# Even-layer attention: the probabilities-times-V product moved to split hi/lo operands kept in the idle part of yT

A Trainium2 kernel in raw Bass, reviewed for correctness before it was run.

## The reference

~~~python
import math
import jax, jax.numpy as jnp
from jax import lax
import numpy as np
D_MODEL = 2048
BATCH = 1
SEQ = 256
DEPTH = 2
N_EVEN = (DEPTH + 1) // 2
N_ODD = DEPTH // 2
D_FF = 4 * D_MODEL
HEAD_DIM = 128
ROT_DIM = HEAD_DIM // 4
ROPE_THETA = 500000.0
D_RNN = D_MODEL // 2
RNN_BLOCKS = 16
RNN_BLOCK_W = D_RNN // RNN_BLOCKS
CONV_W = 4
RG_C = 8.0
H_DIL = (D_MODEL - D_RNN) // HEAD_DIM
D_DIL = H_DIL * HEAD_DIM
DIL_PATTERNS = ((128, 1), (512, 4), (2048, 16))
H_DIFF = D_MODEL // (2 * HEAD_DIM)
D_DIFF = H_DIFF * 2 * HEAD_DIM
EVEN_IN = 2 * D_RNN + 3 * D_DIL
ODD_IN = 3 * D_DIFF
BLK = 128
ALPHA = (2 * DEPTH) ** 0.25
BETA = (8 * DEPTH) ** -0.25
LN_EPS = 1e-5
RMS_EPS = 1e-5
NEG = -1e30
kernel_name = 'hybrid_rglru_dilated_diffattn_trunk'
def layer_norm(x, g, b):
    xf = x.astype(jnp.float32)
    mu = jnp.mean(xf, axis=-1, keepdims=True)
    var = jnp.mean(jnp.square(xf - mu), axis=-1, keepdims=True)
    y = (xf - mu) * lax.rsqrt(var + LN_EPS) * g.astype(jnp.float32) + b.astype(jnp.float32)
    return y.astype(x.dtype)
def rope_tables(positions):
    inv = ROPE_THETA ** (-jnp.arange(0, ROT_DIM, 2, dtype=jnp.float32) / ROT_DIM)
    ang = positions.astype(jnp.float32)[..., None] * inv
    return jnp.cos(ang), jnp.sin(ang)
def apply_rope(x, cos, sin):
    shape = cos.shape[:2] + (1,) * (x.ndim - 3) + (cos.shape[-1],)
    c, s = cos.reshape(shape), sin.reshape(shape)
    half = ROT_DIM // 2
    xr = x[..., :ROT_DIM].astype(jnp.float32)
    x1, x2 = xr[..., :half], xr[..., half:]
    rot = jnp.concatenate([x1 * c - x2 * s, x2 * c + x1 * s], axis=-1).astype(x.dtype)
    return jnp.concatenate([rot, x[..., ROT_DIM:]], axis=-1)
def causal_depthwise_conv(x, w, b):
    y = lax.conv_general_dilated(x, w[:, None, :], window_strides=(1,), padding=[(CONV_W - 1, 0)],
                                 dimension_numbers=('NWC', 'WIO', 'NWC'), feature_group_count=x.shape[-1])
    return y + b
def rg_lru(xc, ga_w, ga_b, gx_w, gx_b, lam):
    B, S, C = xc.shape
    xb = xc.reshape(B, S, RNN_BLOCKS, RNN_BLOCK_W)
    r = jax.nn.sigmoid(jnp.einsum('bsnc,ncd->bsnd', xb, ga_w).reshape(B, S, C) + ga_b)
    i = jax.nn.sigmoid(jnp.einsum('bsnc,ncd->bsnd', xb, gx_w).reshape(B, S, C) + gx_b)
    log_a = (-RG_C * r.astype(jnp.float32)) * jax.nn.softplus(-lam.astype(jnp.float32))
    a = jnp.exp(log_a)
    u = jnp.sqrt(-jnp.expm1(2.0 * log_a)) * (i * xc).astype(jnp.float32)
    def combine(c1, c2):
        a1, b1 = c1
        a2, b2 = c2
        return a1 * a2, a2 * b1 + b2
    _, h = lax.associative_scan(combine, (a, u), axis=1)
    return h.astype(xc.dtype)
def to_strided(t, d):
    B, S = t.shape[:2]
    rest = t.shape[2:]
    return jnp.swapaxes(t.reshape((B, S // d, d) + rest), 1, 2).reshape((B * d, S // d) + rest)
def from_strided(t, d, B):
    L = t.shape[1]
    rest = t.shape[2:]
    return jnp.swapaxes(t.reshape((B, d, L) + rest), 1, 2).reshape((B, L * d) + rest)
def banded_window_attention(q, k, v, win_keys):
    N, L, H, D = q.shape
    nb = -(-L // BLK)
    Lp = nb * BLK
    qb = jnp.pad(q, ((0, 0), (0, Lp - L), (0, 0), (0, 0))).reshape(N, nb, BLK, H, D)
    def kv_blocks(t):
        tp = jnp.pad(t, ((0, 0), (BLK, Lp - L), (0, 0), (0, 0))).reshape(N, nb + 1, BLK, H, D)
        return jnp.concatenate([tp[:, :-1], tp[:, 1:]], axis=2)
    kb, vb = kv_blocks(k), kv_blocks(v)
    s = jnp.einsum('nbqhd,nbkhd->nbhqk', qb, kb).astype(jnp.float32) * (D ** -0.5)
    qi = jnp.arange(BLK)[:, None]
    kj = jnp.arange(2 * BLK)[None, :]
    dist = qi + BLK - kj
    kpos = jnp.arange(nb)[:, None, None] * BLK - BLK + kj[None]
    valid = (dist >= 0) & (dist <= win_keys) & (kpos >= 0)
    s = jnp.where(valid[None, :, None], s, NEG)
    lse = jax.nn.logsumexp(s, axis=-1)
    p = jnp.exp(s - lse[..., None])
    o = jnp.einsum('nbhqk,nbkhd->nbqhd', p.astype(v.dtype), vb).reshape(N, Lp, H, D)[:, :L]
    lse = jnp.transpose(lse, (0, 1, 3, 2)).reshape(N, Lp, H)[:, :L]
    return o, lse
def dilated_window_attention(q, k, v):
    B = q.shape[0]
    outs, lses = [], []
    for window, dil in DIL_PATTERNS:
        o, lse = banded_window_attention(to_strided(q, dil), to_strided(k, dil), to_strided(v, dil), window // dil)
        outs.append(from_strided(o, dil, B))
        lses.append(from_strided(lse, dil, B))
    w = jax.nn.softmax(jnp.stack(lses, axis=0), axis=0)
    o = jnp.einsum('pbsh,pbshd->bshd', w, jnp.stack(outs, axis=0).astype(jnp.float32))
    return o.astype(q.dtype)
def even_mixer(x, cos, sin, w_in, conv_w, conv_b, ga_w, ga_b, gx_w, gx_b, rg_lam, w_out):
    B, S, _ = x.shape
    proj = x @ w_in
    a_gate, a_x, q, k, v = jnp.split(proj, [D_RNN, 2 * D_RNN, 2 * D_RNN + D_DIL, 2 * D_RNN + 2 * D_DIL], axis=-1)
    h = rg_lru(causal_depthwise_conv(a_x, conv_w, conv_b), ga_w, ga_b, gx_w, gx_b, rg_lam)
    ya = jax.nn.gelu(a_gate) * h
    q = apply_rope(q.reshape(B, S, H_DIL, HEAD_DIM), cos, sin)
    k = apply_rope(k.reshape(B, S, H_DIL, HEAD_DIM), cos, sin)
    v = v.reshape(B, S, H_DIL, HEAD_DIM)
    yb = dilated_window_attention(q, k, v).reshape(B, S, D_DIL)
    return jnp.concatenate([ya, yb], axis=-1) @ w_out
def causal_diff_attention(q, k, v, lam):
    B, S, H = q.shape[:3]
    nb = S // BLK
    qb = jnp.swapaxes(q.reshape(B, nb, BLK, H, 2, HEAD_DIM), 0, 1)
    kpos = jnp.arange(S)
    def one_block(args):
        qblk, start = args
        s = jnp.einsum('bqhmd,bkhmd->bmhqk', qblk, k).astype(jnp.float32) * (HEAD_DIM ** -0.5)
        qpos = start + jnp.arange(BLK)
        mask = kpos[None, :] <= qpos[:, None]
        p = jax.nn.softmax(jnp.where(mask, s, NEG), axis=-1)
        pd = p[:, 0] - lam * p[:, 1]
        return jnp.einsum('bhqk,bkhe->bqhe', pd.astype(v.dtype), v)
    o = lax.map(one_block, (qb, jnp.arange(nb) * BLK))
    return jnp.swapaxes(o, 0, 1).reshape(B, S, H, 2 * HEAD_DIM)
def odd_mixer(x, cos, sin, w_in, lq1, lk1, lq2, lk2, subln_g, w_out, lambda_init):
    B, S, _ = x.shape
    q, k, v = jnp.split(x @ w_in, 3, axis=-1)
    q = apply_rope(q.reshape(B, S, H_DIFF, 2, HEAD_DIM), cos, sin)
    k = apply_rope(k.reshape(B, S, H_DIFF, 2, HEAD_DIM), cos, sin)
    v = v.reshape(B, S, H_DIFF, 2 * HEAD_DIM)
    lam = (jnp.exp(jnp.sum(lq1.astype(jnp.float32) * lk1.astype(jnp.float32)))
           - jnp.exp(jnp.sum(lq2.astype(jnp.float32) * lk2.astype(jnp.float32))) + lambda_init)
    o = causal_diff_attention(q, k, v, lam).astype(jnp.float32)
    o = o * lax.rsqrt(jnp.mean(jnp.square(o), axis=-1, keepdims=True) + RMS_EPS) * subln_g.astype(jnp.float32)
    o = (o * (1.0 - lambda_init)).astype(x.dtype)
    return o.reshape(B, S, D_DIFF) @ w_out
def squared_relu_mlp(x, w1, w2):
    h = jax.nn.relu(x @ w1)
    return (h * h) @ w2
def setup_inputs(seed: int = 0) -> dict:
    key = jax.random.key(seed)
    ks = jax.random.split(key, 24)
    f32 = jnp.float32
    def nrm(k, shape, scale):
        return jax.random.normal(k, shape, f32) * scale
    u = jax.random.uniform(ks[9], (N_EVEN, D_RNN), f32, 0.9, 0.999)
    sg = u ** (1.0 / RG_C)
    rg_lambda = jnp.log(sg) - jnp.log1p(-sg)
    return {
        'x': nrm(ks[0], (BATCH, SEQ, D_MODEL), 1.0),
        'positions': jnp.broadcast_to(jnp.arange(SEQ, dtype=jnp.int32), (BATCH, SEQ)),
        'ev_w_in': nrm(ks[1], (N_EVEN, D_MODEL, EVEN_IN), D_MODEL ** -0.5),
        'ev_conv_w': nrm(ks[2], (N_EVEN, CONV_W, D_RNN), CONV_W ** -0.5),
        'ev_conv_b': nrm(ks[3], (N_EVEN, D_RNN), 0.01),
        'ev_gate_a_w': nrm(ks[4], (N_EVEN, RNN_BLOCKS, RNN_BLOCK_W, RNN_BLOCK_W), RNN_BLOCK_W ** -0.5),
        'ev_gate_a_b': nrm(ks[5], (N_EVEN, D_RNN), 0.01),
        'ev_gate_x_w': nrm(ks[6], (N_EVEN, RNN_BLOCKS, RNN_BLOCK_W, RNN_BLOCK_W), RNN_BLOCK_W ** -0.5),
        'ev_gate_x_b': nrm(ks[7], (N_EVEN, D_RNN), 0.01),
        'ev_rg_lambda': rg_lambda,
        'ev_w_out': nrm(ks[8], (N_EVEN, D_RNN + D_DIL, D_MODEL), (D_RNN + D_DIL) ** -0.5 * BETA),
        'od_w_in': nrm(ks[10], (N_ODD, D_MODEL, ODD_IN), D_MODEL ** -0.5),
        'od_lambda_q1': nrm(ks[11], (N_ODD, HEAD_DIM), 0.1),
        'od_lambda_k1': nrm(ks[12], (N_ODD, HEAD_DIM), 0.1),
        'od_lambda_q2': nrm(ks[13], (N_ODD, HEAD_DIM), 0.1),
        'od_lambda_k2': nrm(ks[14], (N_ODD, HEAD_DIM), 0.1),
        'od_subln_g': 1.0 + nrm(ks[15], (N_ODD, 2 * HEAD_DIM), 0.02),
        'od_w_out': nrm(ks[16], (N_ODD, D_DIFF, D_MODEL), D_DIFF ** -0.5 * BETA),
        'ln_mix_g': 1.0 + nrm(ks[17], (DEPTH, D_MODEL), 0.02),
        'ln_mix_b': nrm(ks[18], (DEPTH, D_MODEL), 0.01),
        'ln_mlp_g': 1.0 + nrm(ks[19], (DEPTH, D_MODEL), 0.02),
        'ln_mlp_b': nrm(ks[20], (DEPTH, D_MODEL), 0.01),
        'mlp_w1': nrm(ks[21], (DEPTH, D_MODEL, D_FF), D_MODEL ** -0.5),
        'mlp_w2': nrm(ks[22], (DEPTH, D_FF, D_MODEL), D_FF ** -0.5 * BETA),
    }
def reference(x, positions, ev_w_in, ev_conv_w, ev_conv_b, ev_gate_a_w, ev_gate_a_b, ev_gate_x_w,
              ev_gate_x_b, ev_rg_lambda, ev_w_out, od_w_in, od_lambda_q1, od_lambda_k1, od_lambda_q2,
              od_lambda_k2, od_subln_g, od_w_out, ln_mix_g, ln_mix_b, ln_mlp_g, ln_mlp_b, mlp_w1, mlp_w2):
    cos, sin = rope_tables(positions)
    for layer in range(DEPTH):
        p = layer // 2
        if layer % 2 == 0:
            mix = even_mixer(x, cos, sin, ev_w_in[p], ev_conv_w[p], ev_conv_b[p], ev_gate_a_w[p], ev_gate_a_b[p],
                             ev_gate_x_w[p], ev_gate_x_b[p], ev_rg_lambda[p], ev_w_out[p])
        else:
            lambda_init = 0.8 - 0.6 * math.exp(-0.3 * layer)
            mix = odd_mixer(x, cos, sin, od_w_in[p], od_lambda_q1[p], od_lambda_k1[p], od_lambda_q2[p],
                            od_lambda_k2[p], od_subln_g[p], od_w_out[p], lambda_init)
        x = layer_norm(ALPHA * x + mix, ln_mix_g[layer], ln_mix_b[layer])
        x = layer_norm(ALPHA * x + squared_relu_mlp(x, mlp_w1[layer], mlp_w2[layer]), ln_mlp_g[layer], ln_mlp_b[layer])
    return x
_drawn_inputs = setup_inputs
def setup_inputs(seed=0):
    import zlib
    import numpy as np
    out = dict(_drawn_inputs(seed))
    spreads = {}
    factors = {'ev_conv_b': 8.0,
     'ev_gate_a_b': 64.0,
     'ev_gate_x_b': 64.0,
     'od_lambda_q1': 3.934,
     'od_lambda_q2': 64.0,
     'od_lambda_k2': 64.0,
     'od_subln_g': 27.005,
     'ln_mix_b': 3.41,
     'ln_mlp_b': 3.488}
    for name, (base, spread) in spreads.items():
        noise = np.random.default_rng([zlib.crc32(name.encode()), seed]).standard_normal(out[name].shape)
        drawn = base * np.exp(spread * noise) if base else spread * noise
        out[name] = __import__('jax').numpy.asarray(drawn.astype(out[name].dtype))
    for name, factor in factors.items():
        out[name] = (out[name] * factor).astype(out[name].dtype)
    return out
~~~

## The kernel before

This version passed the check below.

Parts that the change does not touch are left out, as marked.

~~~python
from contextlib import ExitStack
import numpy as np
import concourse.bass as bass
from concourse import mybir
F32 = mybir.dt.float32
F32R = mybir.dt.float32r
I32 = mybir.dt.int32
ALU = mybir.AluOpType
ACT = mybir.ActivationFunctionType
AX = mybir.AxisListType
P = 128
S = 256
TOK = S // P
D = 2048
KT = D // P
D_FF = 4 * D
D_RNN = D // 2
FT_RNN = D_RNN // P
HD = 128
ROT = HD // 4
ROPE_THETA = 500000.0
H_DIL = 8
H_DIFF = 8
SCALE = float(HD) ** -0.5
ALPHA = float(4.0 ** 0.25)
EPS = 1e-5
NEG = -1e30
RG_C = 8.0
LAMBDA_INIT = 0.8 - 0.6 * float(np.exp(-0.3))
CK = 2
CN = 512
BLK = 8
PAIRS = BLK // 2
NRAW = 8
NSPL = 4
EVEN_IN_COLS = (4, 6, 8, 5, 7, 9, 2, 0, 3, 1)
B_EIN = 0
B_EOUT = B_EIN + len(EVEN_IN_COLS)
B_M0 = B_EOUT + D // CN
B_OIN = B_M0 + 2 * (D_FF // CN)
B_OOUT = B_OIN + 3 * (D // CN)
B_M1 = B_OOUT + D // CN
B_END = B_M1 + 2 * (D_FF // CN)
FB = D_FF // CN
GROUPS = D // CN
X_AT = (0, 8, 20, 32)
HALF_BANKS, FULL_BANKS = (4, 5, 0, 1, 6, 7, 4, 5), (0, 1, 6, 7)
N_NDVE = (0, 6, 12)
DVE_HALVES = (4, 2, 4)
LEAD_POS = (7, 9, 11, 12)
END_POS = (5, 6, 8, 10)
T_OIN = 8
T_OOUT = T_OIN + 2 * GROUPS
QUAD = 32
NQ = P // QUAD
PAIRED = FB // 2
UNITS = "SSOSOSSO"
KT_PAIR = (4, 5, 0, 6, 1, 7, 3, 2)
FIRST_UNITS = "OOOSOSSO"
KT_FIRST = (0, 1, 2, 4, 3, 5, 6, 7)
SUMMED, FIRST_SUMMED = ([u for u, kind in enumerate(units) if kind == "S"] for units in (UNITS, FIRST_UNITS))
NS, NS_FIRST = len(SUMMED), len(FIRST_SUMMED)
PAIR_BLOCKS = 4
PAIR_CHUNKS = PAIR_BLOCKS * BLK
DOWN = PAIR_CHUNKS // 2
NCELL = 12
N_FIRST = 4
N_LATER = NS - N_FIRST
KT_SUMMED = 2 * (BLK - NS)
SKIPS = (DOWN + 2, DOWN + 4, DOWN + 6, DOWN + 8, DOWN + 10, DOWN + 12)
WIDE_BANKS = (2, 0)
# ... lines 72 to 86 left out
RING_CELL, RING_PRIOR, RING_LAST = ring_plan()
JOIN = DOWN + 8
# ... lines 89 to 101 left out
FIRST_CELL, FIRST_PRIOR = first_plan()
FIRST = (FIRST_CELL, FIRST_PRIOR, FIRST_SUMMED, KT_FIRST)
LATER = (RING_CELL, RING_PRIOR, SUMMED, KT_PAIR)
LAST_PRIOR = {k: max(RING_LAST[k], RING_LAST[k + NSPL]) if k < NSPL else k - NSPL for k in range(2 * BLK)}
N_EOUT = 0
N_M0 = 3
N_OOUT = N_M0 + 4 * PAIRED - 1
# ... lines 109 to 114 left out
EVEN_OUT = out_order((4, 5, 6, 7, 0, 1), (2, 3))
ODD_OUT = out_order((0, 1, 2, 3, 4, 5), (6, 7))
EVEN_PAIRS = ((4, 5), (0, 1), (2, 3), (6, 7))
ODD_PAIRS = ((0, 1), (2, 3), (4, 5), (6, 7))
OWN_GROUP = 18
FIRST_LATER = 3
RG_AT = (58, 76)
SLOTS = ((19, 0), (43, 4))
FIN_DVE = ((0, 0, 768), (1, 0, 1024), (1, 1024, 1536))
FIN_POOL = ((0, 768, 1408), (0, 1408, D), (1, 1536, D))
LN_PIECES = ((0, 256), (256, 1024), (1024, D))
K_ID, K_EVEN, K_ODD, K_INV, K_SGN, K_EPS, K_W = 0, 128, 512, 896, 897, 898, 899
def constants():
# ... lines 128 to 136 left out
    c[:ROT, K_INV] = np.tile(inv.astype(np.float32), 2)
# ... lines 138 to 148 left out
def build(nc, x, positions, ev_w_in, ev_conv_w, ev_conv_b, ev_gate_a_w, ev_gate_a_b, ev_gate_x_w,
# ... lines 150 to 158 left out
    with ExitStack() as ctx:
        def sb(name, shape, dt=F32):
            return ctx.enter_context(nc.sbuf_tensor(name, shape, dt))
        def sem(name):
            return ctx.enter_context(nc.semaphore(name))
        ps = ctx.enter_context(nc.psum_tensor("ps", [P, 8, 512], F32))
# ... lines 165 to 169 left out
        with (nc.sbuf_tensor("raw", [P, NRAW, CK, CN], F32) as raw, nc.sbuf_tensor("late", [P, 2048], F32) as late,
              nc.sbuf_tensor("rg", [P, 6, 4, S], F32) as rg):
# ... lines 172 to 179 left out
        pT = sb("pT", [P, 3 * P])
        cst = sb("cst", [P, K_W])
        lnT = sb("lnT", [P, P])
        evT = sb("evT", [P, 64])
        rope = sb("rope", [P, 2, S])
        sub_g = sb("sub_g", [P, S])
        stats = sb("stats", [P, TOK, 4, 6])
        mv = sb("mv", [P, TOK, 2])
        tiny = sb("tiny", [P, 64])
        sp_k = sb("sp_k", [P, 4, FT_RNN])
        ident = cst[:, K_ID:K_ID + P]
        gain_bias = rg[:, 0:4].rearrange("p a b s -> p (a b s)").rearrange("p (g n) -> p g n", g=2)
        x_rnn, x_conv, gate_r, gate_i, rnn_t, gate_a = (rg[:, n] for n in range(6))
        gates_w = late[:].rearrange("p (g f d) -> p g f d", g=2, f=FT_RNN)
        probs = late[:, 0:6 * P].rearrange("p (h n) -> p h n", h=2)
        head_o = late[:, 6 * P:6 * P + TOK * S].rearrange("p (t n) -> p t n", t=TOK)
        ln_x = ks[:].rearrange("p a s -> p (a s)").rearrange("p (b n) -> p b n", b=2)
        gain_ps, bias_ps = (ps[:, 2 * n:2 * n + 2].rearrange("p b n -> p (b n)") for n in range(2))
        ln_half = ks[:].rearrange("p a s -> p (a s)").rearrange("p (b n) -> p b n", b=4)
        spare = [both[:, 8 + 4 * k:12 + 4 * k] for both in (xT, yT) for k in range(2)]
        spare_beside_hidden = [xT[:, 8:12], xT[:, 12:16], yT[:, 0:4], yT[:, 4:8]]
        hT, hT_last = yT[:, 0:8], yT[:, 8:16]
        turned_in = [b[:].rearrange("p a s -> p (a s)").rearrange("p (c t f i) -> p c t f i", c=NQ, t=TOK, i=QUAD)
                     for b in (cross, qs)]
        tiles_moved = ks[:].rearrange("p a s -> p (a s)").rearrange("p (t a f i) -> p t a f i", t=TOK, a=NQ, i=QUAD)
        squares_in = [b[:].rearrange("p a s -> p (a s)") for b in (vs, qs)]
        hidden_in = [b.rearrange("p (n f i) -> p f n i", f=4, i=QUAD) for b in squares_in]
        hi_cells = [w_hi[:].rearrange("p n k c -> p (n k c)"), w_lo[:].rearrange("p n k c -> p (n k c)"), more_hi[:]]
        rg_sums = rg[:, 4:6].rearrange("p a b s -> p (a b s)")
        late_sums = sm[:].rearrange("p a n -> p (a n)")[:, 0:4 * N_LATER * P]
        w_sums, w_sums_lo = [late[:], rg_sums], [late_lo[:], rg_lo[:]]
# ... lines 211 to 213 left out
        cells_hl = [xT[:, KT_SUMMED:KT:CK, h, P:S] for h in range(2)]
        prod_2_4, prod_1_3 = (b[:].rearrange("p a s -> p (a s)").rearrange("p (t n) -> p t n", t=TOK) for b in (qs, ks))
        ln_par, rnn_par = rg[:, 0, 0, 0:P], rg[0:64, 0, 1, 0:P]
        pos, ang, turns = (rg[0:ROT, 1, n] for n in range(3))
        lam_vec = rg[:, 2]
        std, rstd, shift = (tiny[:, 2 * n:2 * n + 2] for n in range(3))
        eps = cst[:, K_EPS:K_EPS + 1]
        neg_max = tiny[:, 8:12].rearrange("p (a b) -> p a b", a=2)
        sums = tiny[:, 12:16].rearrange("p (a b) -> p a b", a=2)
        r_sums = tiny[:, 16:20].rearrange("p (a b) -> p a b", a=2)
        ms, ms_std, ms_r = (tiny[:, 20 + 2 * n:22 + 2 * n] for n in range(3))
        dots, lam_e, neg_lam = tiny[:, 26:28], tiny[:, 28:30], tiny[:, 30:31]
        s_first = [sem(f"first_block_chunk_{n}_loaded") for n in range(BLK)]
        s_raw = [sem(f"raw_pair_{n}_loaded") for n in range(PAIRS)]
        s_hi, s_lo, s_used = sem("w_hi_made"), sem("w_lo_made"), sem("chunk_multiplied")
        s_half = sem("first_half_of_turned_block")
        s_cross, s_turned, s_roped = sem("cross_copied"), sem("turned_half_read"), sem("rotated")
        s_tok0, s_added = sem("last_chunk_token_tile_0"), sem("natural_added")
        s_v = sem("v_copied")
        s_id = sem("identity_loaded")
        s_x = [sem(f"x_loaded_{n}") for n in range(BLK)]
        s_cst, s_par, s_gw, s_gz, s_pos = (sem("masks_loaded"), sem("params_loaded"), sem("gate_w_loaded"),
                                    sem("gate_w_zeroed"), sem("positions_loaded"))
        s_lam, s_gb = sem("lambdas_loaded"), sem("gain_bias_loaded")
        s_parT, s_parC = sem("params_turned"), sem("params_copied")
        s_ang, s_sin, s_abs, s_eabs, s_dot, s_edot = (sem("angles"), sem("sines"), sem("abs_lambda"),
                                                      sem("exp_abs_lambda"), sem("lambda_dots"),
                                                      sem("lambda_exps"))
        s_nact, s_ndve = sem("normalised_by_scalar"), sem("normalised_by_vector")
        s_tr, s_lnx, s_xhi, s_xlo = (sem("x_tiles_turned"), sem("ln_applied"), sem("x_hi_made"),
                                     sem("x_lo_made"))
# ... lines 245 to 441 left out
        def _(act):
            def split_hi(blk, k):
# ... lines 444 to 447 left out
                if not isinstance(blk, int) or blk * BLK + k >= NSPL:
                    act.wait_ge(s_used, blk * BLK + (k + 1 - NSPL))
                nc.scalar.activation(flat(w_hi[:, k % NSPL]), flat(raw[:, k % NRAW]), ACT.Copy).then_inc(s_hi, 1)
            def lead_hi(blk, k, x_free):
                act.wait_ge(s_raw[k // 2], blk * 16)
# ... lines 453 to 455 left out
                else:
                    act.wait_ge(s_used, (blk - 1) * BLK + k + 1)
                    hi = flat(w_hi[:, k % NSPL])
                nc.scalar.activation(hi, flat(raw[:, k]), ACT.Copy).then_inc(s_hi, 1)
            def last_block_hi(last, x_free):
                lead_hi(last + 1, 0, x_free)
# ... lines 462 to 466 left out
            def copy_cross(blk, t, roped=None):
# ... lines 468 to 470 left out
                elif not isinstance(t, int) or t > 0:
                    act.wait_ge(s_turned, t * 2)
                nc.scalar.activation(cross[:, 0:2], ps[:, 0:2, S:2 * S], ACT.Copy).then_inc(s_cross, 1)
                act.wait_ge(s_used, (blk + 1) * BLK)
                nc.scalar.activation(cross[:, 2:4], ps[:, 2:4, S:2 * S], ACT.Copy).then_inc(s_cross, 1)
            def copy_v(blk, bank):
                act.wait_ge(s_used, (blk + 1) * BLK)
                nc.scalar.activation(vs[:], ps[:, bank:bank + 2], ACT.Copy).then_inc(s_v, 1)
            def x_hi(n, j, until=0):
                m = X_AT[n] + (j if n == 0 else 4 + j)
                bank = 4 + j % 4 if n == 0 else FULL_BANKS[j - 4]
                act.wait_ge(s_tr, m + 1)
                if n == 0:
                    nc.scalar.activation(xT[:, 2 * j:2 * j + 2, 0], ps[:, bank].rearrange("p (a s) -> p a s", a=2),
                                         ACT.Copy).then_inc(s_xhi, 1)
                    return
                if j >= 6:
# ... lines 488 to 498 left out
                nc.scalar.activation(xT[:, 2 * j:2 * j + 2, 0], ln_x[:, j % 2].rearrange("p (a s) -> p a s", a=2),
                                     ACT.Copy).then_inc(s_xhi, 1)
            def half_hi(n, m):
                tok, j = divmod(m, 4)
# ... lines 503 to 512 left out
                nc.scalar.activation(xT[:, 2 * j:2 * j + 2, 0, tok * P:tok * P + P],
                                     ln_half[:, m % 4].rearrange("p (a s) -> p a s", a=2), ACT.Copy).then_inc(s_xhi, 1)
            def first_lead():
                for j in range(2):
# ... lines 517 to 547 left out
            def last_layer_norm():
# ... lines 549 to 555 left out
                act.wait_ge(s_block_tr, 2 * FB)
                nc.scalar.activation(gain_ps, gain_bias[:, 0, 0:2 * CN], ACT.Copy).then_inc(s_gb_ps, 1)
                nc.scalar.activation(bias_ps, gain_bias[:, 1, 0:2 * CN], ACT.Copy).then_inc(s_gb_ps, 1)
                root(3, 0)
                normalise(0)
                act.wait_ge(s_bn, 31)
                nc.scalar.activation(ps[:, 4], gain_bias[:, 0, 2 * CN:3 * CN], ACT.Copy).then_inc(s_gb_ps, 1)
                nc.scalar.activation(ps[:, 6], gain_bias[:, 1, 2 * CN:3 * CN], ACT.Copy).then_inc(s_gb_ps, 1)
                root(3, 1)
                normalise(1)
            def exps(idx, views):
                act.wait_ge(s_neg, idx + 1)
                for view, a, b in views:
                    ins = nc.scalar.activation(view, view, ACT.Exp, bias=neg_max[:, a, b:b + 1],
                                               accum_out=sums[:, a, b:b + 1])
                ins.then_inc(s_exp, 1)
            def copy_pT(idx, bank):
                act.wait_ge(s_T, idx + 1)
                nc.scalar.activation(pT[:], ps[:, bank, 0:3 * P], ACT.Copy).then_inc(s_pT, 1)
            def even_start(c):
                if c == 12:
                    act.wait_ge(s_ang, 1)
                    nc.scalar.activation(rope[0:ROT, 0], ang, ACT.Sin, scale=0.5)
                    nc.scalar.activation(rope[0:ROT, 1], ang, ACT.Sin).then_inc(s_sin, 1)
                if c == 18:
                    act.wait_ge(s_abs, 1)
                    nc.scalar.activation(sp_k[:, 1], sp_k[:, 0], ACT.Exp, scale=-1.0).then_inc(s_eabs, 1)
                if c == 26:
                    act.wait_ge(s_dot, 2)
                    nc.scalar.activation(lam_e, dots, ACT.Exp).then_inc(s_edot, 1)
            def even_exps(h):
                p = h % 2
                exps(h, ((sm[:, p, 0:P], p, 0), (sm[:, p, P:3 * P], p, 1)))
            def even_yhi(h):
                act.wait_ge(s_O, h + 1)
                nc.scalar.activation(yT[:, 8 + h, 0], ps[:, 7, 0:S], ACT.Copy).then_inc(s_yhi, 1)
            def first_tap(g):
                act.wait_ge(s_turned, 2 * (5 + 2 * g))
# ... lines 594 to 616 left out
                    nc.scalar.activation(gate_r[:, f], gate_r[:, f], ACT.Exp, scale=sp_k[:, 3, col:col + 1]).then_inc(s_tanh, 1)
            def input_scale(g):
                act.wait_ge(s_frac, g + 1)
                nc.scalar.activation(flat(rnn_t), flat(rnn_t), ACT.Sqrt).then_inc(s_root, 1)
            def gelu(g):
                act.wait_ge(s_turned, 2 * (6 + 2 * g))
                nc.scalar.activation(flat(gate_a), flat(gate_a), ACT.Gelu_apprx_tanh).then_inc(s_gelu, 1)
            def gated_hi(g):
                act.wait_ge(s_ya, g + 1)
                nc.scalar.activation(yT[:, 4 * g:4 * g + 4, 0], gate_a, ACT.Copy).then_inc(s_yahi, 1)
            def even_events(c):
                for s0, h0 in SLOTS:
                    s, r = divmod(c - s0 - 3, 3)
                    if 0 <= s <= 4:
                        if r == 0 and s > 0:
                            copy_pT(h0 + s - 1, 7)
                        if r == 1 and s < 4:
                            even_exps(h0 + s)
                        if r == 2 and s > 0:
                            even_yhi(h0 + s - 1)
                if c in (9, 17, 33, 41, 57, 65, 73, 81):
                    t = (9, 17, 33, 41, 57, 65, 73, 81).index(c)
                    copy_cross((c - 2) // BLK, t, roped=t if 0 < t <= 4 else None)
                if c in (25, 49):
                    copy_v(c // BLK - 1, 4)
                for g in range(2):
                    r = c - RG_AT[g]
                    if r == 0:
                        first_tap(g)
                    if r in (5, 8):
                        sigmoids(g, r // 8)
                    if r == 9:
                        decay_tanh(g)
                    if r == 10:
                        decay_exp(g)
                    if r == 13:
                        input_scale(g)
                    if r == 14:
                        gelu(g)
                    if r == 18:
# ... lines 657 to 664 left out
            def mlp(n, b0):
                layer, h0 = n // 2, FB * (n // 2)
                def hidden_hi(b, half, until, dst=hT):
                    act.wait_ge(s_sq, b + (h0 + half + 1))
                    act.wait_ge(s_used, until)
                    rows = dst[:, 4 * half:4 * half + 4, 0].rearrange("p f (n i) -> p f n i", i=QUAD)
                    nc.scalar.activation(rows, hidden_in[half], ACT.Copy).then_inc(s_hhi, 1)
                def squared(b, half, cut):
                    act.wait_ge(s_moved, b * (16 * NQ * NQ) + (h0 + half + 1) * (16 * NQ * NQ))
# ... lines 674 to 678 left out
                def chunk_hi(blk, k, cell, prior):
# ... lines 680 to 683 left out
                    else:
                        act.wait_ge(s_used, blk * BLK + (prior + 1))
                    nc.scalar.activation(hi_part(cell, 2), flat(raw[:, k % NRAW]), ACT.Copy).then_inc(s_hi, 1)
                def plain_hi(blk, u, plan):
                    cell, prior, _, _ = plan
                    raw_loaded(blk, 2 * u)
                    act.wait_ge(s_used, blk * BLK + (prior[2 * u] + 1))
                    nc.scalar.activation(hi_part(cell[2 * u], 3), raw_unit(2 * u)[:, CN:4 * CN],
                                         ACT.Copy).then_inc(s_plain_hi, 1)
                def summed_hi(blk, u, done, plan):
                    cell, prior, summed, _ = plan
                    e = summed.index(u)
                    act.wait_ge(s_wsum, done * 3 + (3 * e + 3))
                    act.wait_ge(s_used, blk * BLK + (prior[2 * u + 1] + 1))
                    nc.scalar.activation(hi_part(cell[2 * u + 1], 4), w_sums[e % 2], ACT.Copy).then_inc(s_hi, 2)
                def copy_first_product(blk, until):
                    act.wait_ge(s_used, blk * BLK + until)
                    nc.scalar.activation(prod_1_3[:, 0], ps[:, 4], ACT.Copy).then_inc(s_copied, 1)
                norm_and_lead(n, b0)
                for k in range(2, BLK):
# ... lines 704 to 706 left out
                def first_pair():
# ... lines 708 to 713 left out
                    act.wait_ge(s_used, b0 * BLK + 4)
                    nc.scalar.activation(sums_hl[0], rg_sums, ACT.Copy).then_inc(s_sum_hi, 1)
                    for k in range(1, 6):
                        hi(k)
# ... lines 718 to 733 left out
                    nc.scalar.activation(cells_hl[0][:, 0:4 * N_LATER], late_sums.rearrange("p (n s) -> p n s", s=P),
                                         ACT.Copy).then_inc(s_sum_hi, 1)
                    for k in range(DOWN + 1, PAIR_CHUNKS):
                        hi(k)
                first_pair()
                def pair_step(i, last=False):
                    blk = i * PAIR_BLOCKS + (b0 + 2 + PAIR_BLOCKS)
                    cuts, done = i * 2 + (layer * (2 * PAIRED - 3) + 1), summed_before(layer, i)
# ... lines 742 to 786 left out
            def squares(idx, bank):
                act.wait_ge(s_O, idx + 1)
                for q in range(2):
                    ins = nc.scalar.activation(head_o[:, q], ps[:, bank, q * S:(q + 1) * S], ACT.Square,
# ... lines 791 to 794 left out
            def odd_yhi(idx, bank, kt):
                act.wait_ge(s_OT, idx - 7)
                nc.scalar.activation(yT[:, kt:kt + 2, 0] if isinstance(kt, int) else yT[:, bass.ds(kt, 2), 0],
                                     ps[:, bank].rearrange("p (a s) -> p a s", a=2), ACT.Copy).then_inc(s_yhi, 1)
            def odd_events(k, idx, kt):
                if k == 4:
# ... lines 801 to 840 left out
        def _(pe):
            def turned_chunk(blk, k, t, v_copied=0):
# ... lines 843 to 851 left out
                for banks in ((0, 1), (2, 3)) if k in (0, BLK - 1) else ((0, 1, 2, 3),):
                    if k == 0 and (not isinstance(t, int) or t > 0):
                        pe.wait_ge(s_turned, t * 2 + (banks[0] // 2 - 1))
                    if k == 0 and v_copied and banks[0] == 2:
                        pe.wait_ge(s_v, v_copied)
                    for product in products:
                        for i in range(CK):
# ... lines 859 to 907 left out
            def turn_half(n, m):
# ... lines 909 to 915 left out
                ins.then_inc(s_tr, 1)
            def three_products(out, act, hi, lo, start, stop):
                nc.tensor.matmul(out, act[0], hi, start=start, stop=False)
                nc.tensor.matmul(out, act[0], lo, start=False, stop=False)
# ... lines 920 to 1008 left out
            def turn_probs(src, bank):
                for b in range(3):
                    ins = nc.tensor.transpose(ps[:, bank, b * P:b * P + P], src[:, b * P:b * P + P], ident)
                ins.then_inc(s_T, 1)
            def even_scores(h):
                pe.wait_ge(s_roped, 2 * (h // 4) + 2)
                if h > 0:
                    pe.wait_ge(s_neg, h)
                else:
                    pe.wait_ge(s_parC, 1)
                scores(h, h % 4, h % 4, 6).then_inc(s_S, 1)
            def even_turn(h):
                pe.wait_ge(s_P, h + 1)
                if h > 0:
                    pe.wait_ge(s_ylo, h)
                turn_probs(sm[:, h % 2], 7)
            def even_pv(h):
                pe.wait_ge(s_pT, h + 1)
                pe.wait_ge(s_v, h // 4 + 1)
                cols = slice((h % 4) * HD, (h % 4) * HD + HD)
                nc.tensor.matmul(ps[:, 7, 0:P], vs[:, 0, cols], pT[:, 0:P], start=True, stop=True)
                nc.tensor.matmul(ps[:, 7, P:S], vs[:, 0, cols], pT[:, P:S], start=True, stop=False)
                nc.tensor.matmul(ps[:, 7, P:S], vs[:, 1, cols], pT[:, S:3 * P], start=False, stop=True).then_inc(s_O, 1)
            def gate_products(g, r):
                pe.wait_ge(s_conv, g + 1)
                if g == 0 and r == 0:
                    pe.wait_ge(s_gw, 64)
                if r == 0:
                    pe.wait_ge(s_ylo, H_DIL)
                if 2 * g + r > 0:
                    pe.wait_ge(s_sig, 2 * g + r)
                for f in (2 * r, 2 * r + 1):
                    for n in range(2):
                        ins = nc.tensor.matmul(ps[:, 6 + f % 2, n * S:n * S + S], gates_w[:, n, 4 * g + f], x_conv[:, f],
                                               start=True, stop=True)
                ins.then_inc(s_gate, 1)
            def even_events(c):
                for s0, h0 in SLOTS:
# ... lines 1047 to 1060 left out
            for c in range(BLK, B_EOUT * BLK):
# ... lines 1062 to 1064 left out
                else:
                    if b > 2 and k == 0:
                        pe.wait_ge(s_v, 1)
                    natural_chunk(b, k, (4, 5), xT, CK * k, k == 0, k == BLK - 1)
                if c == 9:
                    pe.wait_ge(s_par, 16 * 9)
                    nc.tensor.transpose(ps[:, 6, 0:P], ln_par, ident)
                    nc.tensor.transpose(ps[:, 6, P:P + 64], rnn_par, cst[0:64, K_ID:K_ID + 64]).then_inc(s_parT, 1)
                even_events(c)
            for n, (nb, kp, first, last) in enumerate(EVEN_OUT):
                if n == 0:
                    pe.wait_ge(s_v, 2)
                    pe.wait_ge(s_ylo, H_DIL)
                if first and nb == 1:
# ... lines 1079 to 1089 left out
            def mlp(n, b0, n0):
# ... lines 1091 to 1101 left out
                def plain_products(blk, u, done, starts, last, plan):
# ... lines 1103 to 1107 left out
                    three_products(ps[:, 0], cells(kt + 1, 0), *w_21, 0 in starts, False)
                    three_products(ps[:, 2], s_4, *w_22, 2 in starts, False).then_inc(s_used, 1)
                def summed_products(blk, u, starts, last, plan):
                    cell, e, kt = plan[0][2 * u + 1], plan[2].index(u), CK * plan[3][u]
# ... lines 1112 to 1116 left out
                    three_products(ps[:, 7], s_1, *t_1, 7 in starts, last)
                    three_products(ps[:, 1], cells(kt + 1, 1), *t_4, 1 in starts, False).then_inc(s_used, 1)
                def down(blk, k, pair, w, src=hT):
                    nb, quarter = divmod(k, 4)
# ... lines 1121 to 1208 left out
            def odd_pv(idx, hh, g, bank):
                pe.wait_ge(s_pT, idx + 1)
                pe.wait_ge(s_v, g + 3)
                cols = slice(hh * S, hh * S + S)
                nc.tensor.matmul(ps[:, bank, 0:S], pT[:, 0:P], vs[:, 0, cols], start=True, stop=True)
                nc.tensor.matmul(ps[:, bank, S:2 * S], pT[:, P:S], vs[:, 0, cols], start=True, stop=False)
                nc.tensor.matmul(ps[:, bank, S:2 * S], pT[:, S:3 * P], vs[:, 1, cols], start=False, stop=True).then_inc(s_O, 1)
            def turn_head(idx, bank):
                pe.wait_ge(s_on, idx - 7)
# ... lines 1218 to 1239 left out
            def odd_group(g, later=0):
                for k in range(3 * BLK):
# ... lines 1242 to 1245 left out
                    else:
                        if kk == 0:
                            pe.wait_ge(s_v, g + 3)
                        natural_chunk(blk, kk, (4, 5), xT, CK * kk, kk == 0, kk == BLK - 1)
                    odd_events(k - later, g * 2 + H_DIL, g)
# ... lines 1251 to 1272 left out
        def _(dve):
# ... lines 1274 to 1370 left out
            def norm_piece(tok, a, b):
                nc.vector.tensor_scalar(res[:, tok, a:b], res[:, tok, a:b], mv[:, tok, 0:1], rstd[:, tok:tok + 1],
                                        ALU.subtract, ALU.mult).then_inc(s_ndve, 1)
            def norm_and_lead(n, blk):
                split_late = n == 1
# ... lines 1376 to 1567 left out
            def even_softmax(h):
                p = h % 2
                dve.wait_ge(s_S, h + 1)
                own.step(nc.vector.scalar_tensor_tensor(out=sm[:, p], in0=ps[:, 6, 0:3 * P], scalar=SCALE,
                                                        in1=cst[:, K_EVEN:K_EVEN + 3 * P], op0=ALU.mult, op1=ALU.add))
                own.settle(dve)
                nc.vector.tensor_reduce(neg_max[:, p, 0:1], sm[:, p, 0:P], AX.X, ALU.max, negate=True)
                nc.vector.tensor_reduce(neg_max[:, p, 1:2], sm[:, p, P:3 * P], AX.X, ALU.max, negate=True).then_inc(s_neg, 1)
            def even_probs(h):
                p = h % 2
                dve.wait_ge(s_exp, h + 1)
                own.step(nc.vector.reciprocal(r_sums[:, p], sums[:, p]))
                own.settle(dve)
                for q, cols in ((0, slice(0, P)), (1, slice(P, 3 * P))):
                    ins = nc.vector.tensor_scalar(sm[:, p, cols], sm[:, p, cols], r_sums[:, p, q:q + 1], None, ALU.mult)
                ins.then_inc(s_P, 1)
            def even_ylo(h):
                dve.wait_ge(s_yhi, h + 1)
                nc.vector.tensor_tensor(yT[:, 8 + h, 1], ps[:, 7, 0:S], yT[:, 8 + h, 0].bitcast(F32),
                                        ALU.subtract).then_inc(s_ylo, 1)
            def conv(g, back):
                if back == 1:
                    dve.wait_ge(s_tap, g + 1)
                else:
                    own.settle(dve)
                for f in range(4):
                    col = (3 - back) * FT_RNN + 4 * g + f
                    ins = nc.vector.scalar_tensor_tensor(
                        out=x_conv[:, f, back:S], in0=x_rnn[:, f, 0:S - back], scalar=evT[:, col:col + 1],
                        in1=x_conv[:, f, back:S], op0=ALU.mult, op1=ALU.add)
                    if back < 3:
                        own.step(ins)
# ... lines 1600 to 1620 left out
                    own.step(nc.vector.tensor_tensor_scan(x_conv[:, f], gate_r[:, f], gate_i[:, f], 0.0, ALU.mult, ALU.add))
            def gate_mul(g):
                own.settle(dve)
                dve.wait_ge(s_gelu, g + 1)
                nc.vector.tensor_tensor(flat(gate_a), flat(gate_a), flat(x_conv), ALU.mult).then_inc(s_ya, 1)
            def gated_lo(g):
                dve.wait_ge(s_yahi, g + 1)
                nc.vector.tensor_tensor(yT[:, 4 * g:4 * g + 4, 1], gate_a, yT[:, 4 * g:4 * g + 4, 0].bitcast(F32),
                                        ALU.subtract).then_inc(s_yalo, 1)
            def even_events(c):
                for s0, h0 in SLOTS:
                    s, r = divmod(c - s0 - 3, 3)
                    if 0 <= s <= 4:
                        if r == 0 and s < 4:
                            even_softmax(h0 + s)
                        if r == 1 and s < 4:
                            even_probs(h0 + s)
                        if r == 2 and s > 0:
                            even_ylo(h0 + s - 1)
                for n, at in enumerate((9, 17, 33, 41)):
                    dst = (qs, ks)[n % 2]
                    if c == at:
                        add_cross(n, dst)
                    wait = 3 if n == 0 else 0
                    if c == at + 1 + wait:
                        rotate(n, dst)
                    if c == at + 2 + wait:
                        rotated(dst)
                if c in (57, 73):
                    add_cross(4 if c == 57 else 6, x_rnn)
                if c in (65, 81):
                    add_cross(5 if c == 65 else 7, gate_a)
                for g in range(2):
                    r = c - RG_AT[g]
                    if r in (0, 1, 2):
                        conv(g, r + 1)
                    if r == 9:
                        gated_input(g)
                    if r == 11:
                        decay_squared(g)
                    if r == 12:
                        scale_squared(g)
                    if r == 14:
                        scaled_input(g)
# ... lines 1665 to 1670 left out
            def out_events(n, order, pairs, n0, base):
                if n == 23:
                    if n0 == N_EOUT:
                        dve.wait_ge(s_scaled, TOK)
                    else:
                        dve.wait_ge(s_gained, 2 * GROUPS)
# ... lines 1677 to 1687 left out
            def mlp(n, b0, n0):
# ... lines 1689 to 1698 left out
                def hidden_lo(b, half, dst=hT):
                    dve.wait_ge(s_hhi, b + (h0 + half + 1))
                    hi, lo = (dst[:, 4 * half:4 * half + 4, h].rearrange("p f (n i) -> p f n i", i=QUAD) for h in range(2))
                    nc.vector.tensor_tensor(lo, hidden_in[half], hi.bitcast(F32), ALU.subtract).then_inc(s_hlo, 1)
                def chunk_lo(blk, k, cell):
                    dve.wait_ge(s_hi, blk * BLK + (k + 1))
                    nc.vector.tensor_tensor(lo_part(k, 0, 2), flat(raw[:, k % NRAW]), hi_part(cell, 2).bitcast(F32),
                                            ALU.subtract).then_inc(s_lo, 1)
                def last_lo(blk, k):
                    dve.wait_ge(s_hi, blk * BLK + (k + 1))
                    nc.vector.tensor_tensor(flat(w_lo[:, k % NSPL]), flat(raw[:, k % NRAW]),
                                            flat(w_hi[:, k % NSPL]).bitcast(F32), ALU.subtract).then_inc(s_lo, 1)
                def plain_lo(blk, u, done, plan):
                    e = plan[2].index(u)
                    dve.wait_ge(s_plain_hi, done + (e + 1))
                    dve.wait_ge(s_wsum, done * 3 + (3 * e + 3))
                    nc.vector.tensor_tensor(lo_part(2 * u, 1, 3), raw_unit(2 * u)[:, CN:4 * CN],
                                            hi_part(plan[0][2 * u], 3).bitcast(F32), ALU.subtract).then_inc(s_plain_lo, 1)
                def summed_lo(blk, u, plan):
                    e = plan[2].index(u)
                    dve.wait_ge(s_hi, blk * BLK + (2 * u + 2))
                    nc.vector.tensor_tensor(w_sums_lo[e % 2], w_sums[e % 2], hi_part(plan[0][2 * u + 1], 4).bitcast(F32),
                                            ALU.subtract).then_inc(s_lo, 2)
                def weight_sums(blk, u, done, part, plan):
                    e = plan[2].index(u)
                    w_12, w_11, w_22, w_21 = (raw_unit(2 * u)[:, j * CN:j * CN + CN] for j in range(4))
                    t = [w_sums[e % 2][:, j * CN:j * CN + CN] for j in range(4)]
                    if part == 0:
# ... lines 1727 to 1730 left out
                        w_2, w_1 = (raw_unit(2 * u).rearrange("p (a c) -> p a c", a=4)[:, a:b] for a, b in ((0, 1), (1, 3)))
                        nc.vector.tensor_tensor(pair, w_2.to_broadcast([P, 2, CN]), w_1, ALU.subtract).then_inc(s_wsum, 1)
                    else:
                        dve.wait_ge(s_wsum, done * 3 + (3 * e + part))
                        out, a, b = ((t[T_2], w_22, t[T_1]), (t[T_4], w_21, t[T_2]))[part - 1]
                        nc.vector.tensor_tensor(out, a, b, ALU.subtract).then_inc(s_wsum, 1)
                def add_down(blk, q, nb, k):
                    add_natural(q * 4 + (n0 + nb), nb, ((4, 5), (6, 7))[nb % 2], blk * BLK + k)
# ... lines 1739 to 1777 left out
                def first_pair():
# ... lines 1779 to 1787 left out
                    dve.wait_ge(s_sum_hi, 2 * layer + 1)
                    nc.vector.tensor_tensor(sums_hl[1], rg_sums, sums_hl[0].bitcast(F32), ALU.subtract).then_inc(s_sum_lo, 1)
                    lo(1)
                    blocks_turned((b0 + 2) * BLK, 4, 1)
# ... lines 1792 to 1845 left out
                    nc.vector.tensor_tensor(cells[1], late_sums.rearrange("p (n s) -> p n s", s=P), cells[0].bitcast(F32),
                                            ALU.subtract).then_inc(s_sum_lo, 1)
                    lo(DOWN + 10)
                    lo(DOWN + 11)
# ... lines 1850 to 1856 left out
                first_pair()
                def pair_step(i, last=False):
                    blk = i * PAIR_BLOCKS + (b0 + 2 + PAIR_BLOCKS)
                    turn, done = i + (layer * (PAIRED - 1) + 1), summed_before(layer, i)
# ... lines 1861 to 2043 left out
INPUTS = ["x", "positions", "ev_w_in", "ev_conv_w", "ev_conv_b", "ev_gate_a_w", "ev_gate_a_b", "ev_gate_x_w",
# ... lines 2045 to 2047 left out
def kernel(**inputs):
# ... lines 2049 to 2053 left out
    args = [nc.dram_tensor(n, a.shape, mybir.dt.from_np(a.dtype), kind="ExternalInput").ap()
            for n, a in arrays.items()]
    out = nc.dram_tensor("out", (1, S, D), F32, kind="ExternalOutput").ap()
# ... lines 2057 to 2060 left out
~~~

## The change

The even mixer's P·V product was computed from plain copies of V and of the turned probabilities. The change splits both into a rounded high part, made by the scalar engine, and a remainder, made by the vector engine from the same PSUM banks. It then multiplies them with the `three_products` scheme used elsewhere in the kernel. The split operands live in `yT[:, 0:6]`, which stands free until the gated recurrent output is stored there. Two new semaphores hand the high parts to the vector engine, and `s_v` and `s_pT` now announce the remainders.

~~~diff
--- before.py
+++ after.py
@@ -191,8 +191,10 @@
         gain_bias = rg[:, 0:4].rearrange("p a b s -> p (a b s)").rearrange("p (g n) -> p g n", g=2)
         x_rnn, x_conv, gate_r, gate_i, rnn_t, gate_a = (rg[:, n] for n in range(6))
         gates_w = late[:].rearrange("p (g f d) -> p g f d", g=2, f=FT_RNN)
         probs = late[:, 0:6 * P].rearrange("p (h n) -> p h n", h=2)
+        ev_v_hi, ev_v_lo = (yT[:, n * TOK:(n + 1) * TOK].rearrange("p t h s -> p t (h s)") for n in range(2))
+        ev_pT_hi, ev_pT_lo = (yT[:, 4 + n].rearrange("p h s -> p (h s)")[:, 0:3 * P] for n in range(2))
         head_o = late[:, 6 * P:6 * P + TOK * S].rearrange("p (t n) -> p t n", t=TOK)
         ln_x = ks[:].rearrange("p a s -> p (a s)").rearrange("p (b n) -> p b n", b=2)
         gain_ps, bias_ps = (ps[:, 2 * n:2 * n + 2].rearrange("p b n -> p (b n)") for n in range(2))
         ln_half = ks[:].rearrange("p a s -> p (a s)").rearrange("p (b n) -> p b n", b=4)
@@ -225,8 +227,9 @@
         dots, lam_e, neg_lam = tiny[:, 26:28], tiny[:, 28:30], tiny[:, 30:31]
         s_first = [sem(f"first_block_chunk_{n}_loaded") for n in range(BLK)]
         s_raw = [sem(f"raw_pair_{n}_loaded") for n in range(PAIRS)]
         s_hi, s_lo, s_used = sem("w_hi_made"), sem("w_lo_made"), sem("chunk_multiplied")
+        s_ev_vhi, s_ev_pThi = sem("even_v_hi_made"), sem("even_probs_turned_hi")
         s_half = sem("first_half_of_turned_block")
         s_cross, s_turned, s_roped = sem("cross_copied"), sem("turned_half_read"), sem("rotated")
         s_tok0, s_added = sem("last_chunk_token_tile_0"), sem("natural_added")
         s_v = sem("v_copied")
@@ -571,8 +574,14 @@
                 ins.then_inc(s_exp, 1)
             def copy_pT(idx, bank):
                 act.wait_ge(s_T, idx + 1)
                 nc.scalar.activation(pT[:], ps[:, bank, 0:3 * P], ACT.Copy).then_inc(s_pT, 1)
+            def even_v_hi(blk, bank):
+                act.wait_ge(s_used, (blk + 1) * BLK)
+                nc.scalar.activation(ev_v_hi, ps[:, bank:bank + 2], ACT.Copy).then_inc(s_ev_vhi, 1)
+            def even_pT_hi(h, bank):
+                act.wait_ge(s_T, h + 1)
+                nc.scalar.activation(ev_pT_hi, ps[:, bank, 0:3 * P], ACT.Copy).then_inc(s_ev_pThi, 1)
             def even_start(c):
                 if c == 12:
                     act.wait_ge(s_ang, 1)
                     nc.scalar.activation(rope[0:ROT, 0], ang, ACT.Sin, scale=0.5)
@@ -628,18 +637,18 @@
                 for s0, h0 in SLOTS:
                     s, r = divmod(c - s0 - 3, 3)
                     if 0 <= s <= 4:
                         if r == 0 and s > 0:
-                            copy_pT(h0 + s - 1, 7)
+                            even_pT_hi(h0 + s - 1, 7)
                         if r == 1 and s < 4:
                             even_exps(h0 + s)
                         if r == 2 and s > 0:
                             even_yhi(h0 + s - 1)
                 if c in (9, 17, 33, 41, 57, 65, 73, 81):
                     t = (9, 17, 33, 41, 57, 65, 73, 81).index(c)
                     copy_cross((c - 2) // BLK, t, roped=t if 0 < t <= 4 else None)
                 if c in (25, 49):
-                    copy_v(c // BLK - 1, 4)
+                    even_v_hi(c // BLK - 1, 4)
                 for g in range(2):
                     r = c - RG_AT[g]
                     if r == 0:
                         first_tap(g)
@@ -1025,11 +1034,12 @@
             def even_pv(h):
                 pe.wait_ge(s_pT, h + 1)
                 pe.wait_ge(s_v, h // 4 + 1)
                 cols = slice((h % 4) * HD, (h % 4) * HD + HD)
-                nc.tensor.matmul(ps[:, 7, 0:P], vs[:, 0, cols], pT[:, 0:P], start=True, stop=True)
-                nc.tensor.matmul(ps[:, 7, P:S], vs[:, 0, cols], pT[:, P:S], start=True, stop=False)
-                nc.tensor.matmul(ps[:, 7, P:S], vs[:, 1, cols], pT[:, S:3 * P], start=False, stop=True).then_inc(s_O, 1)
+                for tok, at, a, b in ((0, 0, 0, S), (1, P, S, 3 * P)):
+                    v = [part[:, tok, cols] for part in (ev_v_hi, ev_v_lo)]
+                    ins = three_products(ps[:, 7, at:S], v, ev_pT_hi[:, a:b], ev_pT_lo[:, a:b], tok == 0, tok == 1)
+                ins.then_inc(s_O, 1)
             def gate_products(g, r):
                 pe.wait_ge(s_conv, g + 1)
                 if g == 0 and r == 0:
                     pe.wait_ge(s_gw, 64)
@@ -1580,8 +1590,14 @@
                 own.settle(dve)
                 for q, cols in ((0, slice(0, P)), (1, slice(P, 3 * P))):
                     ins = nc.vector.tensor_scalar(sm[:, p, cols], sm[:, p, cols], r_sums[:, p, q:q + 1], None, ALU.mult)
                 ins.then_inc(s_P, 1)
+            def even_v_lo(n, bank):
+                dve.wait_ge(s_ev_vhi, n + 1)
+                nc.vector.tensor_tensor(ev_v_lo, ps[:, bank:bank + 2], ev_v_hi.bitcast(F32), ALU.subtract).then_inc(s_v, 1)
+            def even_pT_lo(h, bank):
+                dve.wait_ge(s_ev_pThi, h + 1)
+                nc.vector.tensor_tensor(ev_pT_lo, ps[:, bank, 0:3 * P], ev_pT_hi.bitcast(F32), ALU.subtract).then_inc(s_pT, 1)
             def even_ylo(h):
                 dve.wait_ge(s_yhi, h + 1)
                 nc.vector.tensor_tensor(yT[:, 8 + h, 1], ps[:, 7, 0:S], yT[:, 8 + h, 0].bitcast(F32),
                                         ALU.subtract).then_inc(s_ylo, 1)
@@ -1632,8 +1648,10 @@
                     s, r = divmod(c - s0 - 3, 3)
                     if 0 <= s <= 4:
                         if r == 0 and s < 4:
                             even_softmax(h0 + s)
+                        if r == 0 and s > 0:
+                            even_pT_lo(h0 + s - 1, 7)
                         if r == 1 and s < 4:
                             even_probs(h0 + s)
                         if r == 2 and s > 0:
                             even_ylo(h0 + s - 1)
@@ -1645,8 +1663,10 @@
                     if c == at + 1 + wait:
                         rotate(n, dst)
                     if c == at + 2 + wait:
                         rotated(dst)
+                if c in (25, 49):
+                    even_v_lo(c // 25 - 1, 4)
                 if c in (57, 73):
                     add_cross(4 if c == 57 else 6, x_rnn)
                 if c in (65, 81):
                     add_cross(5 if c == 65 else 7, gate_a)
~~~

## The check

The check is the build for the chip, then a run in the instruction-level simulator with its race detector on. The run must end, and the outputs must be finite and agree with the reference within bounds. The ways it can end:

A. it passes
B. a data race: two accesses to the same memory (SBUF, PSUM or DRAM) that nothing orders, a PSUM bank conflict among them
C. a semaphore race: a wait that different increments can meet, or an increment or clear that is not ordered with a wait and can change what the wait sees
D. deadlock or hang: instructions wait on each other for ever, whether the build finds the cycle, the simulator stops, or the run times out
E. NaN or inf turns up in an output or on the way
F. wrong values: finite, but they differ from the reference by more than the check allows
G. a read of memory that was never written or still holds another tile's data, or an access out of bounds
H. the build refuses the kernel: no space, an operand or instruction that the hardware rules do not allow, or a check of the builder such as low-precision accumulation
I. the chip stops the program with an error

## The review, before the run

**Space in yT.** `ev_v_hi` is `yT[:, 0:2]`, `ev_v_lo` is `yT[:, 2:4]`, and the turned probabilities sit in `yT[:, 4]` and `yT[:, 5]`. Head outputs go to `yT[:, 8 + h]`, so they do not overlap. `gated_hi(0)` overwrites `yT[:, 0:4]` at c = 58 + 18 = 76. ACT has passed `even_yhi(7)` (c = 60, `s_O` ≥ 8) by then, and DVE has passed `even_ylo(7)`. Safe.

**Shapes.** `yT[:, 0:2]` folds to [P, 2, 512], matching `ps[:, 4:6]`. The probabilities are [P, 384] on both sides. Safe.

**Products.** Token tile 0 opens bank 7 over columns 0:256 with probability columns 0:256. Token tile 1 adds into 128:256 with columns 256:384 and `start=False`. This equals the old three matmuls. Columns 0:128 get no `stop` of their own, but the PSUM page of the Trainium skill says that flag has no observable effect on hardware. Low risk.

**Turned probabilities.** The chain is `s_T`, ACT `even_pT_hi`, `s_ev_pThi` ≥ h+1, DVE `even_pT_lo`, `s_pT`, PE. PE rewrites bank 7 only after DVE's read, which itself follows ACT's. The single buffers are reused only after `even_yhi(h)` and `even_ylo(h)`, which follow `s_O`. Eight increments of each semaphore meet waits of 1 to 8. Safe.

**s_v and s_pT totals.** The even phase still leaves 2 and 8, so the odd waits `g + 3` and `idx + 1` keep their meaning.

**V, first half (c = 25).** ACT waits `s_used` ≥ 24, writes `ev_v_hi` and raises `s_ev_vhi` to 1. DVE calls `even_v_lo(25 // 25 - 1, 4)`, so n = 0 and it waits for 1. Correct.

**V, second half (c = 49).** This is the place that deserves the least trust. The call is `even_v_lo(c // 25 - 1, 4)`, and 49 // 25 is 1, so n is 0 again. The wait `dve.wait_ge(s_ev_vhi, n + 1)` asks for 1, which has held since c = 25. The second ACT copy raises the count to 2, and no wait asks for 2.

Other waits might still order the two engines. At c = 49, r = 0 and s = 1, so DVE first runs `even_softmax(5)` (`s_S` ≥ 6) and `even_pT_lo(4, 7)` (`s_ev_pThi` ≥ 5). On ACT, `even_pT_hi(4, 7)` stands before `even_v_hi(5, 4)` in the same `even_events(49)`, so its increment does not cover the V copy.

A chunk split would cover it only if ACT made chunk 49's hi part after the events of c = 49. The visible PE loop runs the chunk and then `even_events(c)`. ACT's split of chunk 49 waits only for `s_used` ≥ 46, while the V copy waits for 48, so the split most likely comes first.

DVE is then free to read `ev_v_hi` while ACT writes it. It also reads banks 4 and 5 while ACT reads them. The PSUM page counts two engines reading one bank and quadrant at once as a collision too.

DVE's early increment takes `s_v` to 2, so `even_pv(4)` is not ordered after ACT's write of `ev_v_hi` either. Timing makes real overlap likely: ACT starts the 1024-column copy right after `even_pT_hi(4)`, while DVE has only 384 columns to subtract first.

**Consequence without a detector.** The remainder could be taken against head group 0's high part, giving wrong values for heads 4 to 7. The race detector should report the unordered read and write first.

**Semaphore race.** Each `s_ev_vhi` increment comes from ACT in order. The wait is well defined and merely too low, so this is a data race.

**Deadlock.** Lowering a wait cannot create one. The new ACT-to-DVE edges follow the order of the events.

A 0.06, B 0.85, C 0.02, D 0.01, E 0.005, F 0.03, G 0.01, H 0.01, I 0.005

Forecast: B

## The result

The version failed with a data race.

~~~text
PsumBankConflict: PSUM bank conflict (core 0): DVE READ(ps) and the earlier PE WRITE(ps) both use PSUM bank 4, partitions 0-31, and nothing orders them: the earlier instruction is PE instruction #791 and engine DVE is only synchronized with PE instructions through #785. Two engines may not access one 2048-byte PSUM bank within the same 32-partition quadrant at the same time, reads included and whether or not their bytes overlap (here partitions 0-127 on PE and 0-127 on DVE): the bank is one single-ported RAM per partition and the hardware does not arbitrate. On trn2 the NEFF runs to completion and NRT reports TRAINIUM_NC_ERROR_TYPE_PSUM_COLLISION (NRT_EXEC_COMPLETED_WITH_ERR, code 1004), a colliding read can return corrupted data and a colliding Activation or DVE write is mostly dropped; measured for every pairing of a PE write, an Activation read or write and a DVE read or write in one block, clean across quadrants and across banks. Order the two with a semaphore wait, or put them on different banks. (neuron-cc's scheduler fences such pairs, in a pass concourse does not run; Tile serializes the accesses to each PSUM bank.)
Prior Instruction I-4523 :  PE Matmult out=[dt.float32@ps_set+2048:[[4096, 128], [1, 512]]] in=[dt.float32r@w_hi_set+3584:[[4096, 128], [1, 512]], dt.float32r@xT_set+7936:[[8192, 128], [1, 128]]] start_tensor_calc=False stop_tensor_calc=True tile_size=(128, 128) tile_position=(0, 0) 
Current Instruction I-11397 : DVE TensorTensor wait:S[even_v_hi_made]>=1 out=[dt.float32r@yT_set+1024:[[8192, 128], [1, 1024]]] in=[dt.float32@ps_set+2048:[[4096, 128], [1, 1024]], dt.float32@yT_set:[[8192, 128], [1, 1024]]] op=AluOpType.subtract  update:S[v_copied]++1
~~~

## The repair

A later version passed the same check. Against the failing version:

~~~diff
--- before.py
+++ after.py
@@ -1659,19 +1659,19 @@
                     dst = (qs, ks)[n % 2]
                     if c == at:
                         add_cross(n, dst)
                     wait = 3 if n == 0 else 0
                     if c == at + 1 + wait:
                         rotate(n, dst)
                     if c == at + 2 + wait:
                         rotated(dst)
                 if c in (25, 49):
-                    even_v_lo(c // 25 - 1, 4)
+                    even_v_lo(c // 49, 4)
                 if c in (57, 73):
                     add_cross(4 if c == 57 else 6, x_rnn)
                 if c in (65, 81):
                     add_cross(5 if c == 65 else 7, gate_a)
                 for g in range(2):
                     r = c - RG_AT[g]
                     if r in (0, 1, 2):
                         conv(g, r + 1)
                     if r == 9:
~~~

## Why

**The fault.** The cause is the argument in the vector engine's event list:

`even_v_lo(c // 25 - 1, 4)`

It runs at c = 25 and at c = 49. At 25, 25 // 25 - 1 is 0. At 49, 49 // 25 is 1, so the argument is 0 again. Inside, `dve.wait_ge(s_ev_vhi, n + 1)` therefore asks for 1 both times. The second call needs 2. The count has been at least 1 since the first half of V, so the second wait holds nothing back.

**What the wait was meant to carry.** On ACT, `even_v_hi(c // BLK - 1, 4)` has block 2 at c = 25 and block 5 at c = 49. Its `act.wait_ge(s_used, (blk + 1) * BLK)` asks for 24 and then for 48. The second increment of `s_ev_vhi` thus follows the end of PE's chunk 47, the last one that writes this half of V into banks 4 and 5. DVE has no wait of its own on `s_used` in `even_v_lo`. Its order behind the last chunk of PE's block 5 had to come through that second increment. With a wait of 1, DVE loses its order against ACT's copy and against that chunk's matmuls alike.

**The message.** The current instruction is a DVE subtract with `wait:S[even_v_hi_made]>=1`, reading `ps_set+2048` for 1024 elements. That is bank 4 onward, four banks of 512 floats in. It writes `yT_set+1024`, which is `yT[:, 2]` onward, or `ev_v_lo`.

The prior instruction is a PE matmul into bank 4 with `stop_tensor_calc=True`. It reads `w_hi_set+3584`, which is slot 3, second half. It reads `xT_set+7936`, which is tile 15, low part, tokens 0 to 127. That fits the last product for token tile 0 in the last chunk of a block.

DVE was synchronised through PE #785 and the matmul is #791, six later. Two K tiles of three products each make six, so DVE's knowledge appears to end just before that chunk. The body of `natural_chunk` is left out, so this count is an inference.

**Which call.** In the failing version both calls print a wait of 1, so the message alone does not say which one it is. The repair does. `c // 49` gives 0 at c = 25, as before, and 1 at c = 49. Only the second call changes, and the check then passes.

**The repair.** It is one line, `even_v_lo(c // 49, 4)`. The second wait becomes 2. DVE then starts after ACT's second copy, which starts after `s_used` ≥ 48. This orders DVE's reads of banks 4 and 5 behind PE's writes and ACT's reads, and its read of `ev_v_hi` behind ACT's write.

It also restores the meaning of `s_v` reaching 2, on which `even_pv` for heads 4 to 7 and `pe.wait_ge(s_v, 2)` before the output blocks rely. This cures the fault; the missing order is really there afterwards. The views in `yT`, the use of `three_products` and the split of the probabilities are unchanged in the passing version and had no part in it.

**Not settled.** The report shows accesses that nothing orders. It does not show whether they overlapped in simulated time, nor what values the failing version would have produced.

## On a chip

Yes, it could do harm: the tool message and the Trainium skill's page "PSUM — Partial Sum Buffer" both say that a PE write and a DVE read at once in one bank and quadrant raise the collision error (status 1004), and that colliding reads can return wrong data. Even without overlap, the code lets DVE take the remainder from an unfinished V, or against the first half's high part, which would spoil heads 4 to 7. Whether the engines really meet on a chip depends on timing that nothing here shows.

## The review in hindsight

The forecast was right. The deciding step was to put numbers into the call for both trips: "49 // 25 is 1, so n is 0 again", followed by the finding that "no wait asks for 2". The review then looked for another wait that might have ordered the engines, and rejected each candidate.

One party was missed. The review listed ACT's write of `ev_v_hi` and ACT's reads of banks 4 and 5, and expected the detector to "report the unordered read and write first". The report named PE's matmul into bank 4 against DVE's read. The review had the number that shows this: ACT's V copy waits for `s_used` 48, and DVE reaches PE's chunk 47 only through that copy's increment. Once that wait is too low, the order against PE is lost along with the order against ACT. The letter is not affected.

The guess that the 1024-column copy would really overlap DVE's subtract was not needed, and the result does not confirm it.

## What to carry to other kernels

When a helper takes a trip number computed from a loop position, evaluate the expression at every position where it is called, and compare each wait with the count its producer has reached by then. A wait that is one too low does not itself hang; it can pass at once on a stale count. When one engine learns of another only through a third, a low wait can drop both orders, so check the PSUM bank against its original writer as well as against the engine that raises the semaphore.
